# A change to a kernel

A Trainium2 kernel in Tile for eight cores. Each change is traced through the code before it is run; then its result is given, and at the end why.

## The inputs

From the reference program:

~~~python
D_MODEL = 2048
BATCH = 1
SEQ = 256
DEPTH = 1
PLE_DIM = 256
HGRN_HEADS = 8
HGRN_HEAD_DIM = 128
HGRN_WIDTH = HGRN_HEADS * HGRN_HEAD_DIM
HGRN_CHUNK = 64
MOBA_HEADS = 8
MOBA_HEAD_DIM = 128
MOBA_WIDTH = MOBA_HEADS * MOBA_HEAD_DIM
MOBA_BLOCK = 256
MOBA_TOPK = 3
MOBA_QBLOCK = 64
ROPE_THETA = 10000.0
N_GROUPS = 4
EXPERTS_PER_GROUP = 8
N_EXPERTS = N_GROUPS * EXPERTS_PER_GROUP
TOPK_IN_GROUP = 2
D_EXPERT = 512
MOE_ROW_BLOCK = 128
IN_COLS = 4 * HGRN_WIDTH + 3 * MOBA_WIDTH + 2 * D_MODEL
EPS = 1e-6
NEG_INF = -1e30
kernel_name = "hybrid_hgrn2_moba_hmoe_block"
_drawn_inputs = setup_float32
def setup_float32(seed: int = 0) -> dict:
    key = jax.random.key(0)
    ks = jax.random.split(key, 20)
    f32 = jnp.float32
    nrm = lambda k, shape, s: jax.random.normal(k, shape, f32) * s
    gain = lambda k, shape: 1.0 + 0.02 * jax.random.normal(k, shape, f32)
    return {
        "x": nrm(ks[0], (BATCH, SEQ, D_MODEL), 1.0),
        "p": nrm(ks[1], (DEPTH, BATCH, SEQ, PLE_DIM), 1.0),
        "norm_mix_g": gain(ks[2], (DEPTH, D_MODEL)),
        "w_in": nrm(ks[3], (DEPTH, D_MODEL, IN_COLS), D_MODEL ** -0.5),
        "hgrn_lb_raw": nrm(ks[4], (DEPTH + 1, HGRN_WIDTH), 0.5),
        "hgrn_norm_g": gain(ks[5], (DEPTH, HGRN_HEAD_DIM)),
        "w_up_hgrn": nrm(ks[6], (DEPTH, HGRN_WIDTH, D_MODEL), HGRN_WIDTH ** -0.5),
        "w_up_moba": nrm(ks[7], (DEPTH, MOBA_WIDTH, D_MODEL), MOBA_WIDTH ** -0.5),
        "w_out": nrm(ks[8], (DEPTH, D_MODEL, D_MODEL), D_MODEL ** -0.5),
        "norm_ffn_g": gain(ks[9], (DEPTH, D_MODEL)),
        "w_router_group": nrm(ks[10], (DEPTH, D_MODEL, N_GROUPS), D_MODEL ** -0.5),
        "w_router_expert": nrm(ks[11], (DEPTH, D_MODEL, N_EXPERTS), D_MODEL ** -0.5),
        "w_exp_gate": nrm(ks[12], (DEPTH, N_EXPERTS, D_MODEL, D_EXPERT), D_MODEL ** -0.5),
        "w_exp_up": nrm(ks[13], (DEPTH, N_EXPERTS, D_MODEL, D_EXPERT), D_MODEL ** -0.5),
        "w_exp_down": nrm(ks[14], (DEPTH, N_EXPERTS, D_EXPERT, D_MODEL), D_EXPERT ** -0.5),
        "norm_ple_g": gain(ks[15], (DEPTH, D_MODEL)),
        "w_ple_gate": nrm(ks[16], (DEPTH, D_MODEL, D_MODEL), D_MODEL ** -0.5),
        "w_ple_proj": nrm(ks[17], (DEPTH, PLE_DIM, D_MODEL), PLE_DIM ** -0.5),
        "norm_final_g": gain(ks[18], (D_MODEL,)),
    }
def setup_float32(seed=0):
    import zlib
    import numpy as np
    out = dict(_drawn_inputs(seed))
    spreads = {}
    factors = {'hgrn_norm_g': 3.319, 'norm_ple_g': 49.601, 'norm_final_g': 8.09, 'norm_ffn_g': 2.817}
    for name, (base, spread) in spreads.items():
        noise = np.random.default_rng([zlib.crc32(name.encode()), seed]).standard_normal(out[name].shape)
        drawn = base * np.exp(spread * noise) if base else spread * noise
        out[name] = __import__('jax').numpy.asarray(drawn.astype(out[name].dtype))
    for name, factor in factors.items():
        out[name] = (out[name] * factor).astype(out[name].dtype)
    return out
def setup_inputs():
    return {k: jnp.asarray(v).astype(jnp.bfloat16) for k, v in setup_float32(0).items()}
~~~

## The kernel

This version passes the check below. Parts that the changes do not touch are left out, as marked.

~~~python
import numpy as np
from contextlib import ExitStack
import concourse.bass as bass
import concourse.tile as tile
from concourse import mybir
from concourse.libnrt import PhysicalAddress, get_dma_mask_from_physical, logical_to_physical_core_id
BF = mybir.dt.bfloat16
H16 = mybir.dt.float16
F32 = mybir.dt.float32
U8 = mybir.dt.uint8
I32 = mybir.dt.int32
A = mybir.ActivationFunctionType
O = mybir.AluOpType
AX = mybir.AxisListType
ET = mybir.EngineType
ALL8 = ("core_a", "core_b", "hbm")
GROUPS = [list(range(8))]
EPS = 1e-6
D = 2048
STEP = 32
NLE = "natural_log_exp_and_others"
EXPSET = "exp_and_others"
def input_shard_spec():
    return {
        "hgrn_lb_raw": (None, ALL8),
        "w_up_hgrn": (None, None, ALL8),
        "w_up_moba": (None, None, ALL8),
        "w_out": (None, None, ALL8),
        "norm_ffn_g": (None, ALL8),
        "w_router_group": (None, ALL8, None),
        "w_router_expert": (None, ALL8, None),
        "w_exp_gate": (None, ALL8, None, None),
        "w_exp_up": (None, ALL8, None, None),
        "w_exp_down": (None, ALL8, None, None),
        "norm_ple_g": (None, ALL8),
        "w_ple_gate": (None, None, ALL8),
        "w_ple_proj": (None, None, ALL8),
        "norm_final_g": (ALL8,),
    }
def _trig():
    inv = (10000.0 ** (-np.arange(64, dtype=np.float32) / np.float32(64))).astype(np.float32)
    ang = np.arange(256, dtype=np.float32)[None, :] * inv[:, None]
    return np.concatenate([np.cos(ang), np.sin(ang)], 1).astype(np.float16)
def kernel(tc, ins, outs):
    nc = tc.nc
    trig_d = nc.inline_tensor(_trig(), name="cst_trig")
    pid = nc.partition_id()
    V, S, G, T, SP = nc.vector, nc.scalar, nc.gpsimd, nc.tensor, nc.sync
    w_in = ins["w_in"][0]
    with ExitStack() as ctx:
        ctx.enter_context(nc.allow_non_contiguous_dma("small parameter loads"))
        wp = ctx.enter_context(tc.sbuf_pool(name="wp", bufs=29))
        mp = ctx.enter_context(tc.sbuf_pool(name="mp", bufs=1))
        pp = ctx.enter_context(tc.psum_pool(name="pp", bufs=8))
        def ps(shape, dt=F32):
            return pp.tile(shape, dt, name="ps", tag="ps")
        def sb(name, shape, dt=F32, tag=None, bufs=None):
            if tag is None:
                return mp.tile(shape, dt, name=name)
            return mp.tile(shape, dt, name=name, tag=tag, bufs=bufs or 1)
        def tmp(name, shape=(128, 256), dt=F32):
            return mp.tile(list(shape), dt, name=name, tag="t1", bufs=8)
        def big(name, tag, dt, pat, **kw):
            n = 4160 if dt in (BF, H16) else 2080
            t = mp.tile([128, n], dt, name=name, tag=tag)
            return t[:, 0:n - n // 65].rearrange(pat, **kw)
        dmas = []
        def wload(srcs, shape, sub=None, into=None, grain=512):
            t = wp.tile([128] + shape, BF, name="w", tag="w") if into is None else into
            dsts = [t[:]] if sub is None else sub(t)
            for d_, s_ in zip(dsts, srcs):
                n_ = d_.shape[1]
                m_ = max(1, n_ * d_.shape[2] // grain)
                for h_ in range(m_):
                    r_ = slice(h_ * n_ // m_, (h_ + 1) * n_ // m_)
                    i_ = SP.dma_start(out=d_[:, r_], in_=s_[:, r_])
                    ahead = 6 if grain == 512 else 4
                    if len(dmas) >= ahead:
                        tc.add_manual_dep(
                            i_.ins, dmas[-ahead].ins.name,
                            mybir.DependencyInfo(mybir.DependencyClass.Sync, mybir.DependencyReason.DATA),
                            reason="pace the weight stream",
                        )
                    dmas.append(i_)
            return t
        def allgather(stream, send, recv, pat="R p f -> S p R f"):
            with tc.collective(replica_groups=GROUPS, shared_outs=[recv], sems=1, stream=stream) as cc:
                (r,) = cc.sems
                inc = cc.remote_dma_broadcast_einops(recv, send, remote_sem=r, repeat=pat)
                cc.wait_inc(r, inc, acquire=[recv])
        def alltoall(stream, send, recv):
            with tc.collective(replica_groups=GROUPS, shared_outs=[recv], sems=1, stream=stream) as cc:
                (r_,) = cc.sems
                inc = cc.remote_dma_broadcast_einops(recv, send, remote_sem=r_, rearrange="R p S f -> S p R f")
                cc.wait_inc(r_, inc, acquire=[recv])
        def to_rank0(stream, sends, recv):
            with tc.collective(replica_groups=GROUPS, shared_outs=[recv[:, a] for a in range(2)], sems=2, stream=stream) as cc:
                for arm in tc.SwitchCoreId([ET.Pool], n=256):
                    rank = arm.logical % 8
                    to = logical_to_physical_core_id(arm.logical - rank, arm.node_id_4, trn_type="TRN2")
                    pa, mask = PhysicalAddress.from_phys(to), get_dma_mask_from_physical(arm.pa.phys, to)
                    for a in range(2):
                        cc.remote_dma(recv[:, a, rank, :], sends[a], remote_sem=cc.sems[a], pid=pa.pnc, routing_id=pa.rid,
                                      dma_engine_mask=mask)
                        if rank == 0:
                            n = 0
                            for k in range(8):
                                src = logical_to_physical_core_id(arm.logical + k, arm.node_id_4, trn_type="TRN2")
                                n += bin(get_dma_mask_from_physical(src, to)).count("1")
                            cc.wait_inc(cc.sems[a], n, acquire=[recv[:, a]])
        def swap(stream, send, recv):
            with tc.collective(replica_groups=GROUPS, shared_outs=[recv], sems=1, stream=stream) as cc:
                (r,) = cc.sems
                for arm in tc.SwitchCoreId([ET.Pool], n=256):
                    rank = arm.logical % 8
                    to = logical_to_physical_core_id(arm.logical - rank + (rank ^ 1), arm.node_id_4, trn_type="TRN2")
                    pa, mask = PhysicalAddress.from_phys(to), get_dma_mask_from_physical(arm.pa.phys, to)
                    cc.remote_dma(recv, send, remote_sem=r, pid=pa.pnc, routing_id=pa.rid, dma_engine_mask=mask)
                    back = get_dma_mask_from_physical(to, arm.pa.phys)
                    cc.wait_inc(r, bin(back).count("1"), acquire=[recv])
        def kp(ap):
            return ap.rearrange("(k p) c -> p k c", p=128)
        ctx.enter_context(tc.manual_schedule(engines={ET.PE, ET.Activation, ET.DVE, ET.SP}))
        x_sb = big("x_sb", "B0", BF, "p (a d) -> p a d", a=2)
        xs = ins["x"][0].rearrange("(a p) d -> p a d", p=128)
        for a in range(2):
# ... lines 127 to 134 left out
        V.tensor_scalar(out=identb_[:], in0=diff[:], scalar1=0.0, scalar2=None, op0=O.is_equal)
        V.tensor_scalar(out=trib_[:], in0=diff[:], scalar1=0.0, scalar2=None, op0=O.is_gt)
# ... lines 137 to 141 left out
        V.tensor_copy(out=iota_[:], in_=tcol[:, 0:32])
        iotab = iota_[:]
        slot_i32 = sb("slot_i32", [128, 1], I32)
        V.tensor_scalar(out=slot_i32[:], in0=srow[:, 0:1], scalar1=31, scalar2=None, op0=O.bitwise_and)
        slot_i = sb("slot_i", [128, 1])
        V.tensor_copy(out=slot_i[:], in_=slot_i32[:])
        xbits = sb("xbits", [128, 128], I32, tag="t1", bufs=8)
        V.tensor_tensor(out=xbits[:], in0=srow[:], in1=tcol[:], op=O.bitwise_xor)
        xf = sb("xf", [128, 128], tag="t1", bufs=8)
        V.tensor_mul(out=xf[:], in0=xbits[:], in1=trib)
        V.tensor_scalar(out=xbits[:], in0=xf[:].bitcast(I32), scalar1=23, scalar2=None, op0=O.logical_shift_right)
        cstm = sb("cstm", [128, 8, 128], U8)
        V.tensor_copy(out=cstm[:, 0, :], in_=identb)
        for l in range(7):
            V.tensor_scalar(out=cstm[:, l + 1, :], in0=xbits[:], scalar1=127.0 + l, scalar2=None, op0=O.is_equal)
        neg = sb("neg", [128, 128], BF, tag="t1", bufs=8)
        V.tensor_scalar(out=neg[:], in0=diff[:], scalar1=-64.0, scalar2=None, op0=O.is_equal)
        V.scalar_tensor_tensor(out=rotb, in0=diff[:], scalar=64.0, in1=neg[:], op0=O.is_equal, op1=O.subtract)
        own_, oth_, pair_ = pid % 2, (pid + 1) % 2, (pid // 2) * 256
        def pair_cols(base):
            return [wload([kp(w_in[kk * 1024:(kk + 1) * 1024, bass.ds(pair_ + base, 256)])], [8, 256], grain=1024) for kk in range(2)]
        w_fq = pair_cols(oth_ * 1024)
        w_vg = pair_cols(own_ * 1024 + 2048)
# ... lines 165 to 169 left out
        for nm, base in (("a", 7168), ("b", 9216)):
            for kk in range(2):
                w_g[nm, kk] = wload([kp(w_in[kk * 1024:(kk + 1) * 1024, bass.ds(pid * 256 + base, 256)])], [8, 256], grain=1024)
        w_uh = wload([kp(ins["w_up_hgrn"][0])], [8, 256])
        w_um = wload([kp(ins["w_up_moba"][0])], [8, 256])
        w_o = [wload([kp(ins["w_out"][0, kk * 1024:(kk + 1) * 1024, :])], [8, 256]) for kk in range(2)]
# ... lines 176 to 184 left out
        G.tensor_copy(out=identf[:], in_=identb)
        identh = sb("identh", [128, 128], H16)
        G.tensor_copy(out=identh[:], in_=identb)
        ehot_ = sb("ehot", [128, 4], BF)
        G.affine_select(out=ehot_[:], in_=onesb[:, 0:4], pattern=[[-32, 4]], compare_op=O.is_ge, fill=0.0, base=0, channel_multiplier=1)
        G.affine_select(out=ehot_[:], in_=ehot_[:], pattern=[[32, 4]], compare_op=O.is_ge, fill=0.0, base=31, channel_multiplier=-1)
        ehot = ehot_[:]
        twice = sb("twice", [64, 2, 64], H16)
        G.tensor_copy(out=twice[:], in_=identb[0:64, 0:64].unsqueeze(1).to_broadcast([64, 2, 64]))
        causal = sb("causal", [128, 128])
        G.tensor_scalar(out=causal[:], in0=trib, scalar1=-1e30, scalar2=None, op0=O.mult)
# ... lines 196 to 204 left out
        V.tensor_copy(out=par[:], in_=pr[:])
        g_mix, g_hn, lbr = par[:, 0:16], par[:, 16:17], par[:, 17:19]
        V.scalar_tensor_tensor(out=jk[1][:], in0=x_sb[:, 1, :], scalar=1.0, in1=x_sb[:, 1, :], op0=O.mult, op1=O.mult,
                               accum_out=ss0[:, 1:2])
        xh = big("xh", "B1", H16, "p (k t) -> p k t", k=16)
        xl = big("xl", "B2", H16, "p (k t) -> p k t", k=16)
        pts = []
        for k4 in range(4):
            pt = ps([128, 4, 256], BF)
            pts.append(pt)
            for k in range(4):
                for a in range(2):
                    T.transpose(pt[:, k, a * 128:(a + 1) * 128],
                                x_sb[:, a, (k4 * 4 + k) * 128:(k4 * 4 + k + 1) * 128], identb)
        rs = sb("rs", [128, 2])
        dg = tmp("dg", (128, 2, 128))
        th = sb("th", [128, 1])
        V.tensor_sub(out=th[:], in0=lbr[:, 0:1], in1=lbr[:, 1:2])
        V.tensor_scalar(out=th[:], in0=th[:], scalar1=-80.0, scalar2=None, op0=O.max)
        for k4 in range(4):
            for k in range(4):
# ... lines 226 to 248 left out
        G.tensor_copy(out=xo[:], in_=x_sb[:, :, bass.ds(pid * 256, 256)])
        S.preload_act_table_set(EXPSET)
        lb = sb("lb", [128, 1])
        V.tensor_scalar(out=lb[:], in0=th[:], scalar1=1.0, scalar2=None, op0=O.add)
        V.reciprocal(out=lb[:], in_=lb[:])
        hA = sb("hA", [128, 1])
        V.tensor_scalar(out=hA[:], in0=lb[:], scalar1=-0.5, scalar2=0.5, op0=O.mult, op1=O.add)
        hB = sb("hB", [128, 1])
        V.tensor_scalar(out=hB[:], in0=lb[:], scalar1=0.5, scalar2=0.5, op0=O.mult, op1=O.add)
        gn = sb("gn", [128, 1])
        V.tensor_scalar(out=gn[:], in0=g_hn, scalar1=0.5, scalar2=None, op0=O.mult)
        def projT(w, two, mid=None):
            p_ = ps([128, 256])
            for kt in range(16):
                T.matmul(p_[:], lhsT=w(kt), rhs=xh[:, kt, :], start=kt == 0, stop=kt == 15 and not two)
                if two:
                    T.matmul(p_[:], lhsT=w(kt), rhs=xl[:, kt, :], start=False, stop=kt == 15)
                if mid is not None:
                    mid(kt)
            return p_
        def pair_proj(w, two, blocks=(0, 1), p_=None, mid=None):
            p_ = ps([128, 512]) if p_ is None else p_
            for kt in range(16):
                for b in blocks:
                    w_ = w[kt // 8][:, kt % 8, b * 128:(b + 1) * 128]
                    o_, first, last = p_[:, b * 256:(b + 1) * 256], kt == 0 and b == blocks[0], kt == 15 and b == blocks[-1]
                    T.matmul(o_, lhsT=w_, rhs=xh[:, kt, :], start=first, stop=last and not two)
                    if two:
                        T.matmul(o_, lhsT=w_, rhs=xl[:, kt, :], start=False, stop=last)
                if kt == 7 and mid is not None:
                    mid()
            return p_
        prb = ps([128, 256])
        p_fq = pair_proj(w_fq, False, mid=lambda: T.matmul(prb[:], lhsT=onesf[:, 0:128], rhs=dg[:].rearrange("p a t -> p (a t)"),
                                                           start=True, stop=True))
        rsB = sb("rsB", [128, 256])
        V.tensor_copy(out=rsB[:], in_=prb[:])
        cosR = sb("cosR", [128, 256], tag="cosR")
        sinR = sb("sinR", [128, 256])
        def flat(t):
            return t[:].rearrange("p k t -> p (k t)")
        def mine(t):
            return flat(t)[:, bass.ds(own_ * 256, 256)]
        def theirs(t):
            return flat(t)[:, bass.ds(oth_ * 256, 256)]
        def share(stream, p_, both, recv):
            z = tmp("z_" + stream)
            V.tensor_mul(out=z[:], in0=p_[:, bass.ds(oth_ * 256, 256)], in1=rsB[:])
            swap(stream, z[:], recv[:])
            V.tensor_mul(out=mine(both), in0=p_[:, bass.ds(own_ * 256, 256)], in1=rsB[:])
# ... lines 299 to 301 left out
        def gate_z(p_, name):
            z = tmp(name)
            V.tensor_mul(out=z[:], in0=p_[:], in1=rsB[:])
            return z
        def tanh_half(z, name, out=None):
            t_ = tmp(name) if out is None else out
            S.activation(out=t_[:] if out is None else out, in_=z, func=A.Tanh, scale=0.5)
            return t_
        t_fq = sb("t_fq", [128, 2, 256], tag="x1")
        S.activation(out=mine(t_fq), in_=mine(z_fq), func=A.Tanh, scale=0.5)
        S.activation(out=theirs(t_fq), in_=r_fq[:], func=A.Tanh, scale=0.5)
        V.tensor_copy(out=theirs(z_fq), in_=r_fq[:])
        zq = z_fq[:, 1, :]
        fg = tmp("fg")
        V.tensor_scalar(out=fg[:], in0=t_fq[:, 0, :], scalar1=hA[:, 0:1], scalar2=hB[:, 0:1], op0=O.mult, op1=O.add)
        V.tensor_scalar(out=fg[:], in0=fg[:], scalar1=1e-19, scalar2=None, op0=O.max)
        kk_ = sb("kk", [128, 256], tag="kk")
        V.tensor_scalar(out=kk_[:], in0=fg[:], scalar1=-1.0, scalar2=1.0, op0=O.mult, op1=O.add)
        kk16 = sb("kk16", [128, 256], H16)
        G.tensor_copy(out=kk16[:], in_=kk_[:])
        q2 = sb("q2", [128, 256], tag="q2")
        V.scalar_tensor_tensor(out=q2[:], in0=t_fq[:, 1, :], scalar=1.0, in1=zq, op0=O.add, op1=O.mult)
        q16 = sb("q16", [128, 256], H16)
        G.tensor_copy(out=q16[:], in_=q2[:])
        S.preload_act_table_set(NLE)
        lf = tmp("lf")
        S.activation(out=lf[:], in_=fg[:], func=A.Ln)
        bb = sb("bb", [128, 256], tag="bb")
        V.tensor_tensor_scan(out=bb[:], data0=onesf[:], data1=lf[:], initial=0.0, op0=O.mult, op1=O.add)
        p_vg = pair_proj(w_vg, True)
        p_tr = ps([128, 512])
        T.matmul(p_tr[:], lhsT=twice[:].rearrange("k a m -> k (a m)"), rhs=trigf[:], start=True, stop=True)
        z_vg = sb("z_vg", [128, 2, 256], tag="Tb")
        dd = big("dd", "B0", F32, "p (l t) -> p l t", l=8)
        qd = sb("qd", [128, 8, 256], H16, tag="B5")
        kd = sb("kd", [128, 8, 256], H16, tag="B4")
        r_vg = sb("r_vg", [128, 256], tag="sndM1")
        share("vg", p_vg, z_vg, r_vg)
        for l in range(8):
# ... lines 341 to 349 left out
            if l in (4, 7):
                ls = slice(0, 4) if l == 4 else slice(4, 8)
                V.tensor_mul(out=qd[:, ls, :], in0=dd[:, ls, :], in1=q2[:].unsqueeze(1).to_broadcast([128, 4, 256]))
        def level(l):
            p_s = ps([128, 2, 128])
            for i in range(2):
                sl = slice(i * 128, (i + 1) * 128)
                if l < 0:
                    T.matmul(p_s[:, i, :], lhsT=kk16[:, sl], rhs=q16[:, sl], start=True, stop=True)
                else:
                    T.matmul(p_s[:, i, :], lhsT=kd[:, l, sl], rhs=qd[:, l, sl], start=True, stop=True)
            V.copy_predicated(out=acc[:], mask=cstm[:, l + 1:l + 2, :].to_broadcast([128, 2, 128]), data=p_s[:])
        def gate_proj(nm, j, two, mid=None):
            return projT(lambda kt: w_g[nm, kt // 8][:, kt % 8, j * 128:(j + 1) * 128], two, mid)
        V.tensor_mul(out=cosR[:], in0=p_tr[:, 0:256], in1=rsB[:])
        V.tensor_mul(out=sinR[:], in0=p_tr[:, 256:512], in1=rsB[:])
# ... lines 366 to 374 left out
        V.tensor_copy(out=par2[:], in_=pr2[:])
        g_ple, g_ffn = par2[:, 0:2], par2[:, 2:4]
        V.tensor_scalar(out=g_ple, in0=g_ple, scalar1=1.0 / 32.0, scalar2=None, op0=O.mult)
# ... lines 378 to 381 left out
        V.tensor_copy(out=wrs[:, :, 0:36], in_=wr[:])
        V.tensor_sub(out=wrs[:, :, 36:72], in0=wr[:], in1=wrs[:, :, 0:36])
# ... lines 384 to 386 left out
        def fold_T(g):
            pt = ps([128, 2, 2, 128], BF)
            for i in range(2):
                for j in range(2):
                    T.transpose(pt[:, i, j, :], w_o[g // 4][:, 2 * (g % 4) + i, j * 128:(j + 1) * 128], identb)
            wTs[g] = mp.tile([128, 2, 2, 128], BF, name="wT", tag="t1", bufs=8)
            S.activation(out=wTs[g][:], in_=pt[:], func=A.Copy)
        def fold(g):
            if g % 4 == 0:
                wTs["p"] = ps([128, 4, 2, 36])
            pw = wTs["p"]
            for i in range(2):
                for j in range(2):
                    for h in range(2):
                        T.matmul(pw[:, g % 4, i, :], lhsT=wTs[g][:, i, j, :], rhs=wrs[:, j, h * 36:(h + 1) * 36],
                                 start=g % 4 == 0 and i + j + h == 0, stop=g % 4 == 3 and i + j + h == 3)
            if g % 4 == 3:
                S.activation(out=sndW[:, g - 3:g + 1], in_=pw[:], func=A.Copy)
        def x_logits():
            pt = ps([128, 2, 256], BF)
            for j in range(2):
                for a in range(2):
                    T.transpose(pt[:, j, a * 128:(a + 1) * 128], xo[:, a, j * 128:(j + 1) * 128], identb)
            xoT = mp.tile([128, 2, 256], BF, name="xoT", tag="t1", bufs=8)
            S.activation(out=xoT[:], in_=pt[:], func=A.Copy, scale=2.0)
            pl = ps([36, 256])
            for j in range(2):
                for h in range(2):
                    T.matmul(pl[:], lhsT=wrs[:, j, h * 36:(h + 1) * 36], rhs=xoT[:, j, :], start=j + h == 0, stop=j + h == 2)
            S.activation(out=lgx[:], in_=pl[:], func=A.Copy)
        lgx = sb("lgx", [36, 256], tag="trigf")
        p_mv = ps([128, 2, 256])
        for a in range(2):
            for k in range(8):
                T.matmul(p_mv[:, a, :], lhsT=xh[:, bass.ds(own_ * 8 + k, 1), a * 128:(a + 1) * 128].rearrange("p k t -> p (k t)"),
                         rhs=w_mv[:, k, :], start=a == 0 and k == 0, stop=a == 1 and k == 7)
        smv = sb("smv", [128, 2, 128], H16, tag="x1T")
        for a in range(2):
            S.activation(out=smv[:, a, :], in_=p_mv[:, a, bass.ds(oth_ * 128, 128)], func=A.Copy, scale=rs[:, a:a + 1])
        r_mv = sb("r_mv", [128, 2, 128], H16, tag="vh")
        swap("mv", smv[:].rearrange("p a c -> p (a c)"), r_mv[:].rearrange("p a c -> p (a c)"))
        omv = sb("omv", [128, 2, 128], tag="bb")
        for a in range(2):
            S.activation(out=omv[:, a, :], in_=p_mv[:, a, bass.ds(own_ * 128, 128)], func=A.Copy, scale=rs[:, a:a + 1])
        vm = sb("vm", [128, 2, 128], H16)
        gt = {"b": sb("gate_b", [128, 2, 256], tag="Ta")}
        p_gb0 = gate_proj("b", 0, False)
        p_r = ps([128, 512])
        T.matmul(p_r[:], lhsT=rotb, rhs=kr[:], start=True, stop=True)
        kq = sb("kq", [128, 2, 256], H16)
        skq = sb("skq", [128, 256], H16)
        def rope(who, out):
            ra, rb = tmp("ra"), tmp("rb")
            V.tensor_mul(out=ra[:], in0=p_kq[:, bass.ds(who * 256, 256)], in1=cosR[:])
            V.tensor_mul(out=rb[:], in0=p_r[:, bass.ds(who * 256, 256)], in1=sinR[:])
            V.tensor_add(out=out, in0=ra[:], in1=rb[:])
        rope(oth_, skq[:])
        r_kq = sb("r_kq", [128, 256], H16, tag="jk2")
        swap("kq", skq[:], r_kq[:])
        for l in range(0, 4):
            level(l)
        fold_T(0)
        fold_T(1)
        V.tensor_copy(out=theirs(z_vg), in_=r_vg[:])
        V.tensor_mul(out=gt["b"][:, 0, :], in0=p_gb0[:], in1=rsB[:])
        p_vh = ps([128, 2, 128])
        vh = sb("vhh", [128, 2, 128], tag="kk")
        def between(kt):
            if kt % 2 == 0 and kt < 12:
                fold_T(2 + kt // 2)
                fold(kt // 2)
            if kt == 5:
                for a in range(2):
                    T.transpose(p_vh[:, a, :], z_vg[:, 0, a * 128:(a + 1) * 128], identf[:])
                S.activation(out=vh[:], in_=p_vh[:], func=A.Copy)
        p_gb1 = gate_proj("b", 1, False, between)
        fold(6)
        fold(7)
        alltoall("ew", sndW[:].rearrange("p s j f -> p s (j f)"), evW[:])
        zog = z_vg[:, 1, :]
        og3 = sb("og3", [128, 256], tag="q2")
        V.tensor_scalar(out=og3[:], in0=zog, scalar1=-80.0, scalar2=None, op0=O.max)
        S.activation(out=og3[:], in_=og3[:], func=A.Exp, scale=-1.0)
        S.activation(out=og3[:], in_=og3[:], func=A.Ln, bias=onesf[:, 0:1])
        S.activation(out=og3[:], in_=og3[:], func=A.Exp, scale=-1.0)
        x_logits()
        p_s7 = ps([128, 128])
        for l in range(4, 7):
            level(l)
        T.matmul(p_s7[:], lhsT=kd[:, 7, 0:128], rhs=qd[:, 7, 128:256], start=True, stop=True)
        V.scalar_tensor_tensor(out=og3[:], in0=og3[:], scalar=gn[:, 0:1], in1=zog, op0=O.mult, op1=O.mult)
        sc01 = sb("sc01", [128, 128])
        S.activation(out=sc01[:], in_=p_s7[:], func=A.Copy)
        rope(own_, mine(kq))
        V.tensor_copy(out=theirs(kq), in_=r_kq[:])
        p_o = ps([128, 256])
        T.matmul(p_o[:, 0:128], lhsT=vh[:, 0, :], rhs=acc[:, 0, :], start=True, stop=True)
        T.matmul(p_o[:, 128:256], lhsT=vh[:, 0, :], rhs=sc01[:], start=True, stop=False)
        T.matmul(p_o[:, 128:256], lhsT=vh[:, 1, :], rhs=acc[:, 1, :], start=False, stop=True)
        osq = tmp("osq")
        S.activation(out=osq[:], in_=p_o[:], func=A.Square)
        V.tensor_mul(out=gt["b"][:, 1, :], in0=p_gb1[:], in1=rsB[:])
        p_m = ps([128, 256])
        T.matmul(p_m[:], lhsT=onesf[:, 0:128], rhs=osq[:], start=True, stop=True)
        rso = tmp("rso")
        S.activation(out=rso[:], in_=p_m[:], func=A.Ln, scale=0.25 / 128.0, bias=epsb[:, 0:1])
        S.activation(out=rso[:], in_=rso[:], func=A.Exp, scale=-0.5)
        S.preload_act_table_set(EXPSET)
        V.tensor_mul(out=rso[:], in0=rso[:], in1=og3[:])
        oh = tmp("oh")
        V.tensor_mul(out=oh[:], in0=p_o[:], in1=rso[:])
        def hilo(send, src):
            V.tensor_copy(out=send[:, 0:256], in_=src)
            V.tensor_sub(out=send[:, 256:512], in0=src, in1=send[:, 0:256])
        sndH = sb("sndH", [128, 512], H16)
        evH = big("evH", "B3", H16, "p (r f) -> p r f", r=8)
        hilo(sndH, oh[:])
        allgather("e1h", sndH[:], evH)
        scale = 128.0 ** -0.5
        V.tensor_add(out=vm[:], in0=omv[:], in1=r_mv[:])
        P_ = [sb("P0", [128, 128], H16), sb("P1", [128, 256], H16)]
        p_sc = []
        for a in range(2):
            n = 128 * (a + 1)
            p_s = ps([128, n])
            T.matmul(p_s[:], lhsT=kq[:, 1, a * 128:(a + 1) * 128], rhs=kq[:, 0, 0:n], start=True, stop=True)
            p_sc.append(p_s)
        p_ga0 = gate_proj("a", 0, True)
        for a in range(2):
            n = 128 * (a + 1)
            p_s = p_sc[a]
            sm = tmp("sm%d" % a)
            if a == 1:
                S.activation(out=sm[:, 0:128], in_=p_s[:, 0:128], func=A.Copy)
            V.tensor_add(out=sm[:, n - 128:n], in0=p_s[:, n - 128:n], in1=causal[:])
            mx = sb("mx%d" % a, [128, 1])
            V.reduce_max(out=mx[:], in_=sm[:, 0:n], axis=AX.X)
            V.tensor_scalar(out=mx[:], in0=mx[:], scalar1=-scale, scalar2=None, op0=O.mult)
            sumv = sb("sum%d" % a, [128, 1])
            S.activation(out=sm[:, 0:n], in_=sm[:, 0:n], func=A.Exp, scale=scale, bias=mx[:, 0:1], accum_out=sumv[:])
            V.reciprocal(out=sumv[:], in_=sumv[:])
            V.tensor_scalar(out=P_[a][:], in0=sm[:, 0:n], scalar1=sumv[:, 0:1], scalar2=None, op0=O.mult)
        S.activation(out=gt["b"][:], in_=gt["b"][:], func=A.Tanh, scale=0.5)
        gt["a"] = sb("gate_a", [128, 2, 256], tag="Tb")
        tanh_half(gate_z(p_ga0, "gz")[:], "", out=gt["a"][:, 0, :])
        p_t = ps([128, 3, 128], H16)
        T.transpose(p_t[:, 0, :], P_[0][:], identh[:])
        T.transpose(p_t[:, 1, :], P_[1][:, 0:128], identh[:])
        T.transpose(p_t[:, 2, :], P_[1][:, 128:256], identh[:])
        PT = sb("PT", [128, 3, 128], H16)
        V.tensor_copy(out=PT[:], in_=p_t[:])
        p_om = ps([128, 256])
        T.matmul(p_om[:, 0:128], lhsT=vm[:, 0, :], rhs=PT[:, 0, :], start=True, stop=True)
        T.matmul(p_om[:, 128:256], lhsT=vm[:, 0, :], rhs=PT[:, 1, :], start=True, stop=False)
        T.matmul(p_om[:, 128:256], lhsT=vm[:, 1, :], rhs=PT[:, 2, :], start=False, stop=True)
        sndA = sb("sndA", [128, 256], H16)
        evA = sb("evA", [128, 8, 256], H16, tag="B4")
        V.tensor_copy(out=sndA[:], in_=p_om[:])
        allgather("e1a", sndA[:], evA[:])
        def up_h(j):
            p_ = ps([128, 256])
            for r in range(8):
                for i in range(2):
                    T.matmul(p_[:], lhsT=w_uh[:, r, j * 128:(j + 1) * 128], rhs=evH[:, r, i * 256:(i + 1) * 256],
                             start=r == 0 and i == 0, stop=r == 7 and i == 1)
            return p_
        def gated(nm, j, p_):
            m_ = tmp("m" + nm)
            V.scalar_tensor_tensor(out=m_[:], in0=gt[nm][:, j, :], scalar=1.0, in1=p_[:], op0=O.add, op1=O.mult)
            return m_
        def up_m(j):
            p_ = ps([128, 256])
            for r in range(8):
                T.matmul(p_[:], lhsT=w_um[:, r, j * 128:(j + 1) * 128], rhs=evA[:, r, :], start=r == 0, stop=r == 7)
            return p_
        sndM = [sb("sndM%d" % j, [128, 512], H16, tag="sndM%d" % j)[:, 0:256] for j in range(2)]
        evM = []
        p_l = ps([36, 256])
        def merge(j, ma, p_):
            m_ = gated("b", j, p_)
            V.tensor_add(out=sndM[j], in0=m_[:], in1=ma[:])
            evM.append(big("evM%d" % j, "B%d" % j, H16, "p (r f) -> p r f", r=8)[:, :, 0:256])
            allgather("e2%d" % j, sndM[j], evM[j])
            V.tensor_add(out=m_[:], in0=m_[:], in1=ma[:])
            return m_
        def logits(j, m_):
            T.matmul(p_l[:], lhsT=wW[:, j * 36:(j + 1) * 36], rhs=m_[:], start=j == 0, stop=j == 1)
        ma0 = gated("a", 0, up_h(0))
        m0_ = merge(0, ma0, up_m(0))
        p_uh1 = up_h(1)
        p_ga1 = gate_proj("a", 1, True)
        wW = sb("wW", [128, 72])
        V.tensor_reduce(out=wW[:], in_=evW[:].rearrange("p r f -> p f r"), axis=AX.X, op=O.add)
        logits(0, m0_)
        tanh_half(gate_z(p_ga1, "gz")[:], "", out=gt["a"][:, 1, :])
        p_um1 = up_m(1)
        m1_ = merge(1, gated("a", 1, p_uh1), p_um1)
        logits(1, m1_)
        lgT, evR, evL = (sb(nm, [36, 8, 32], tag=tag) for nm, tag in (("lgT", "kr"), ("evR", "bb"), ("evLT", "acc")))
        lgo = sb("lgo", [36, 32])
        V.tensor_add(out=lgT[:].rearrange("p r t -> p (r t)"), in0=p_l[:], in1=lgx[:])
        alltoall("e3r", lgT[:], evR[:])
        p_gr = ps([128, 512])
        T.matmul(p_gr[:], lhsT=onesb[0:1, :], rhs=grow[:], start=True, stop=True)
        V.tensor_scalar(out=gfin_b[:], in0=p_gr[:, 256:512], scalar1=1.0 / 16.0, scalar2=None, op0=O.mult)
        V.tensor_copy(out=gffn_b[:], in_=p_gr[:, 0:256])
        p_x = [ps([128, 256]) for a in range(2)]
        def x1_mm(j, a):
            for r in range(8):
                kt = 2 * r + j
                T.matmul(p_x[a][:], lhsT=evM[j][:, r, a * 128:(a + 1) * 128], rhs=w_o[kt // 8][:, kt % 8, :],
                         start=j == 0 and r == 0, stop=j == 1 and r == 7)
        x1 = sb("x1", [128, 2, 256], tag="x1")
        x1T = sb("x1T", [128, 2, 256], tag="x1T")
        x1g = sb("x1g", [128, 512], BF, tag="vh")
        jk2 = sb("jk2", [128, 256], BF, tag="jk2")
        ss1 = sb("ss1", [128, 2])
        evS1 = sb("evS1", [128, 8, 2])
        for j in range(2):
            for a in range(2):
                x1_mm(j, a)
        V.tensor_reduce(out=lgo[:], in_=evR[:].rearrange("p r t -> p t r"), axis=AX.X, op=O.add)
        allgather("e3b", lgo[:], evL[:])
        for a in range(2):
            V.scalar_tensor_tensor(out=x1[:, a, :], in0=p_x[a][:], scalar=0.5, in1=xo[:, a, :], op0=O.mult, op1=O.add)
            S.activation(out=jk2[:], in_=x1[:, a, :], func=A.Square, accum_out=ss1[:, a:a + 1])
        V.tensor_mul(out=x1g[:].rearrange("p (a c) -> p a c", a=2), in0=x1[:], in1=gffn_b[:].unsqueeze(1).to_broadcast([128, 2, 256]))
        allgather("e3s", ss1[:], evS1[:])
        p_lg = ps([128, 2, 36])
        for a in range(2):
            T.transpose(p_lg[:, a, :], evL[:, 4 * a:4 * a + 4, :].rearrange("p r t -> p (r t)"), identf[0:36, 0:36])
        lg = sb("lg", [128, 2, 36])
        V.tensor_copy(out=lg[:], in_=p_lg[:])
        gmx = sb("gmx", [128, 2, 1])
        V.reduce_max(out=gmx[:], in_=lg[:, :, 0:4], axis=AX.X)
        goh = sb("goh", [128, 2, 4])
        V.tensor_tensor(out=goh[:], in0=lg[:, :, 0:4], in1=gmx[:].to_broadcast([128, 2, 4]), op=O.is_equal)
        V.tensor_scalar(out=goh[:], in0=goh[:], scalar1=1e30, scalar2=-1e30, op0=O.mult, op1=O.add)
        em = sb("em", [128, 2, 32])
        for a in range(2):
            V.tensor_tensor(out=em[:, a, :].rearrange("p (g e) -> p g e", g=4),
                            in0=lg[:, a, 4:36].rearrange("p (g e) -> p g e", g=4),
                            in1=goh[:, a, :].unsqueeze(2).to_broadcast([128, 4, 8]), op=O.add)
        m8 = sb("m8", [128, 2, 8])
        for a in range(2):
            V.max(out=m8[:, a, :], in_=em[:, a, :])
        selb = sb("selb", [128, 2, 32], BF)
        V.tensor_tensor(out=selb[:], in0=em[:], in1=m8[:, :, 1:2].to_broadcast([128, 2, 32]), op=O.is_ge)
        p_c = ps([128, 2, 32])
        T.matmul(p_c[:, 0, :], lhsT=trib, rhs=selb[:, 0, :], start=True, stop=True)
        T.matmul(p_c[:, 1, :], lhsT=onesb[:], rhs=selb[:, 0, :], start=True, stop=False)
        T.matmul(p_c[:, 1, :], lhsT=trib, rhs=selb[:, 1, :], start=False, stop=True)
        sel = sb("sel", [128, 2, 32])
        V.tensor_scalar(out=sel[:], in0=selb[:], scalar1=-512.0, scalar2=512.0, op0=O.mult, op1=O.add)
        pos = sb("pos", [128, 2, 32], BF)
        V.tensor_add(out=pos[:], in0=sel[:], in1=p_c[:])
        gx = big("gx", "B3", BF, "p (h q) -> p h q", h=2)
        selm = gx[:, 0, :].rearrange("p (a s) -> p a s", a=2)
        xgs = gx[:, 1, :].rearrange("p (s j q) -> p s j q", s=8, j=2)
        def choose(chosen, pos_):
            for h in range(2):
                for a in range(2):
                    es = slice(16 * h, 16 * h + 16)
                    V.tensor_tensor(out=chosen[:, a, :].rearrange("p (e s) -> p e s", e=32)[:, es, :],
                                    in0=iotab.unsqueeze(1).to_broadcast([128, 16, 32]),
                                    in1=pos_[:, a, es].unsqueeze(2).to_broadcast([128, 16, 32]), op=O.is_equal)
        choose(selm, pos)
        def gather(stream, chosen, send, recv):
            for h in range(2):
                for j in range(2):
                    p_g = ps([128, 512])
                    for a in range(2):
                        T.matmul(p_g[:], lhsT=x1g[:, a * 256 + j * 128:a * 256 + (j + 1) * 128],
                                 rhs=chosen[:, a, h * 512:(h + 1) * 512], start=a == 0, stop=a == 1)
                    dst, src = send[:, 4 * h:4 * h + 4, j, :], p_g[:].rearrange("p (s q) -> p s q", s=4)
                    if j == 0:
                        V.tensor_copy(out=dst, in_=src)
                    else:
                        S.activation(out=dst, in_=src, func=A.Copy)
            alltoall(stream, send.rearrange("p s j q -> p s (j q)"), recv.rearrange("p r j q -> p r (j q)"))
        xg = sb("xg", [128, 8, 2, 128], BF, tag="B4")
        gather("e3a", selm, xgs, xg[:])
# ... lines 669 to 671 left out
        most = sb("most", [128, 1])
        V.reduce_max(out=most[:], in_=p_n[:], axis=AX.X)
        most_i = sb("most_i", [128, 1], I32)
        V.tensor_copy(out=most_i[:], in_=most[:])
        S.preload_act_table_set(NLE)
        u1 = sb("u1", [128, 2, 1])
        V.tensor_reduce(out=u1[:], in_=evS1[:].rearrange("p r f -> p f r"), axis=AX.X, op=O.add)
        rs2 = sb("rs2", [128, 2, 1])
        S.activation(out=rs2[:], in_=u1[:], func=A.Ln, scale=1.0 / D, bias=epsb[:, 0:1])
        S.activation(out=rs2[:], in_=rs2[:], func=A.Exp, scale=-0.5)
        gd = sb("gd", [128, 2, 4])
        V.tensor_sub(out=gd[:], in0=lg[:, :, 0:4], in1=gmx[:].to_broadcast([128, 2, 4]))
        V.tensor_mul(out=gd[:], in0=gd[:], in1=rs2[:].to_broadcast([128, 2, 4]))
# ... lines 685 to 689 left out
        V.tensor_copy(out=own[:, :, 0:4], in_=em[:, :, bass.ds(pid * 4, 4)])
        V.tensor_copy(out=own[:, :, 4:5], in_=m8[:, :, 1:2])
        V.tensor_sub(out=own[:], in0=own[:], in1=m8[:, :, 0:1].to_broadcast([128, 2, 5]))
        V.tensor_mul(out=own[:], in0=own[:], in1=rs2[:].to_broadcast([128, 2, 5]))
# ... lines 694 to 697 left out
        V.scalar_tensor_tensor(out=den[:], in0=eo[:, :, 4:5], scalar=1.0, in1=gsum[:], op0=O.add, op1=O.mult)
        V.reciprocal(out=den[:], in_=den[:])
        inf5 = sb("inf5", [128, 2, 5])
        V.tensor_mul(out=inf5[:, :, 0:4], in0=eo[:, :, 0:4], in1=den[:].to_broadcast([128, 2, 4]))
        V.tensor_copy(out=inf5[:, :, 4:5], in_=rs2[:])
        selmf = sb("selmf", [128, 2, 128], tag="cosR")
        G.tensor_copy(out=selmf[:], in_=selm[:, :, bass.ds(pid * 128, 128)])
        ev6 = mp.tile([128, 2, 8, 130], F32, name="ev6", tag="B3")
        G.memset(ev6[:], 1.0)
        spare = {25: sb("wxB5", [128, 4, 512], BF, tag="B5")}
        for i, tag in enumerate(("B2", "B1", "B0")):
            two = big("wx" + tag, tag, BF, "p (h k f) -> p h k f", h=2, k=4)
            for h in range(2):
                spare[26 + 2 * i + h] = two[:, h]
# ... lines 712 to 736 left out
        def slot_scales(p_):
# ... lines 738 to 742 left out
            ws = sb("ws", [128, 1], tag="ws")
            V.reduce_sum(out=ws[:], in_=wtmp[:], axis=AX.X)
            hrs = sb("hrs", [128, 1], tag="hrs")
            V.tensor_scalar(out=hrs[:], in0=rs_s, scalar1=0.5, scalar2=None, op0=O.mult)
            wsr = sb("wsr", [128, 1], tag="wsr")
            V.tensor_scalar(out=wsr[:], in0=ws[:], scalar1=rs_s, scalar2=hrs[:, 0:1], op0=O.mult, op1=O.mult)
            return hrs, wsr
        def glu(p_gate, p_up, scales, tg, actT):
            hrs, wsr = scales
            S.activation(out=tg, in_=p_gate[:], func=A.Tanh, scale=hrs[:, 0:1])
            V.scalar_tensor_tensor(out=tg, in0=tg, scalar=1.0, in1=p_gate[:], op0=O.add, op1=O.mult)
            act = sb("act", [128, 512], BF, tag="kk")
            V.scalar_tensor_tensor(out=act[:], in0=p_up[:], scalar=wsr[:, 0:1], in1=tg, op0=O.mult, op1=O.mult)
            p_at = ps([128, 4, 128], BF)
            for k in range(4):
                T.transpose(p_at[:, k, :], act[:, k * 128:(k + 1) * 128], identb)
            V.tensor_copy(out=actT[:], in_=p_at[:])
# ... lines 760 to 763 left out
        G.tensor_copy(out=expand[:], in_=identb[0:32, 0:32].unsqueeze(2).to_broadcast([32, 32, 32]))
        selT2 = big("selT", "B0", BF, "p (r t) -> p r t", r=16)
        selT = selT2[:, 0:8, :]
        def slots_T(pos_, dst):
            p_pt2 = ps([32, 256], BF)
            for a in range(2):
                T.transpose(p_pt2[:, a * 128:(a + 1) * 128], pos_[:, a, :], identb)
            posT = sb("posT", [32, 256], BF, tag="posT")
            V.tensor_copy(out=posT[:], in_=p_pt2[:])
            for r in range(8):
                p_r = ps([128, 256])
                T.matmul(p_r[:], lhsT=expand[:, 4 * r:4 * r + 4, :].rearrange("k e s -> k (e s)"), rhs=posT[:], start=True, stop=True)
                V.tensor_scalar(out=dst[:, r, :], in0=p_r[:], scalar1=slot_i[:, 0:1], scalar2=None, op0=O.is_equal)
        slots_T(pos, selT)
        most_r = nc.values_load(most_i[0:1, 0:1], engines=[ET.PE, ET.Activation, ET.DVE, ET.Pool], min_val=0, max_val=256)
        def further(rd):
            with tc.If(most_r > STEP * rd):
                pos_ = sb("pos_", [128, 2, 32], BF, tag="pos_")
                V.tensor_scalar(out=pos_[:], in0=pos[:], scalar1=-float(STEP) * rd, scalar2=None, op0=O.add)
                g2 = big("g2", "B1", BF, "p (h q) -> p h q", h=2)
                chosen = g2[:, 0, :].rearrange("p (a s) -> p a s", a=2)
                send = g2[:, 1, :].rearrange("p (s j q) -> p s j q", s=8, j=2)
                recv = sb("recv", [128, 8, 2, 128], BF, tag="B4")
                choose(chosen, pos_)
                gather("o3", chosen, send, recv[:])
                chosen_f = sb("chosen_f", [128, 2, 128], tag="cosR")
                G.tensor_copy(out=chosen_f[:], in_=chosen[:, :, bass.ds(pid * 128, 128)])
# ... lines 791 to 794 left out
                def load(src):
                    w = mp.tile([128, 512], BF, name="w1", tag="t1", bufs=8)
                    G.dma_start(out=w[:], in_=src)
                    return w
                pg, pu = ps([128, 512]), ps([128, 512])
                for kt in range(16):
# ... lines 801 to 806 left out
                glu(pg, pu, scales, sb("tg2", [128, 512], tag="Ta")[:], aT)
                y2 = big("y2", "B2", BF, "p (h r c) -> p h r c", h=2, r=8)
                for n in range(4):
                    p_ = ps([128, 512])
# ... lines 811 to 829 left out
        sndY = sb("sndY", [128, 8, 256], BF, tag="B4")
        evY = big("evY", "B2", BF, "p (r c) -> p r c", r=16)[:, 0:8, :]
        evP = big("evP", "B1", BF, "p (a r f) -> p a r f", a=2, r=8)
        for n in range(4):
            p_y = [ps([128, 256]) for _ in range(2)]
            for e in range(4):
                src = [wd_d[e, :, n * 512 + i * 256:n * 512 + (i + 1) * 256].rearrange("(k p) d -> p k d", p=128) for i in range(2)]
                if n == 3 and e == 3:
                    wd = [wload([src[i]], [4, 256]) for i in range(2)]
                else:
                    w_ = wload([wd_d[e, :, n * 512:(n + 1) * 512].rearrange("(k p) d -> p k d", p=128)], [4, 512])
                    wd = [w_[:, :, i * 256:(i + 1) * 256] for i in range(2)]
# ... lines 842 to 849 left out
        w_pp = wload([kp(ins["w_ple_proj"][0])], [2, 256])
        p_sb = sb("p_sb", [128, 2, 256], BF, tag="sndH")
        SP.dma_start(out=p_sb[:], in_=ins["p"][0, 0].rearrange("(a p) d -> p a d", p=128))
        w_pg.append(wload([kp(ins["w_ple_gate"][0, 1024:2048, :])], [8, 256]))
        for d_ in dmas[behind:]:
            tc.add_manual_dep(d_.ins, y_last.ins.name,
                              mybir.DependencyInfo(mybir.DependencyClass.Sync, mybir.DependencyReason.DATA),
                              reason="behind the expert outputs")
        alltoall("e4", sndY[:], evY)
        def rsqrt16(name, u, n, between=None):
# ... lines 860 to 864 left out
            for c in (3.0, 12.0):
                if n == 1:
                    V.scalar_tensor_tensor(out=w[:], in0=y, scalar=u[:, 0:1], in1=y, op0=O.mult, op1=O.mult)
                else:
                    V.tensor_mul(out=w[:], in0=y, in1=y)
                    V.tensor_mul(out=w[:], in0=w[:], in1=u[:])
                V.scalar_tensor_tensor(out=y, in0=w[:], scalar=c, in1=y, op0=O.subtract, op1=O.mult)
                if between is not None and c == 3.0:
                    between()
            return y
        def keep_busy(n):
            p_w = ps([128, 256])
            for _ in range(n):
                T.matmul(p_w[:], lhsT=identb, rhs=selT[:, 0, :], start=True, stop=True)
        keep_busy(22)
        x2T = sb("x2T", [128, 2, 2, 128], tag="Tb")
# ... lines 881 to 885 left out
        for a in range(2):
# ... lines 887 to 892 left out
            for j in range(2):
                V.scalar_tensor_tensor(out=sndP[:, a, j, :], in0=p_t2[:, j, :], scalar=g_ple[:, j:j + 1], in1=x1Tg[:, j, ta],
                                       op0=O.mult, op1=O.add)
            allgather("e5%d" % a, sndP[:, a].rearrange("p j t -> p (j t)"), evP[:, a])
            V.tensor_add(out=x2T[:, a], in0=p_t2[:], in1=x1T[:, :, ta])
            S.activation(out=sq[:, a], in_=x2T[:, a], func=A.Square)
# ... lines 899 to 905 left out
        V.tensor_scalar(out=ss2[:], in0=p_ss[:], scalar1=1.0 / D, scalar2=EPS / 8.0, op0=O.mult, op1=O.add)
        allgather("e5s", ss2[:], evS[:])
        pT = sb("pT", [128, 2, 256], BF, tag="bb")
        S.activation(out=pT[:], in_=p_pt[:], func=A.Copy)
# ... lines 910 to 924 left out
        u2 = sb("u2", [128, 2])
        V.tensor_reduce(out=u2[:], in_=evS[:].rearrange("p r f -> p f r"), axis=AX.X, op=O.add)
        hr = rsqrt16("hr", u2, 2)
        hx = sb("hx", [128, 2, 256], H16, tag="x1")
# ... lines 929 to 933 left out
        G.memset(l16[:], float(np.log(16.0)))
        tz = [tmp("tz", dt=H16) for _ in range(2)]
        for a in range(2):
            V.tensor_add(out=hx[:, a, :], in0=p_x2[a][:].rearrange("p j c -> p (j c)"), in1=hpp[:, a, :])
# ... lines 938 to 948 left out
        def scaled(a, h, rf, n):
            r_ = slice(4 * h, 4 * h + 4)
            if n < 256:
                S.activation(out=o3[a][:, r_, n:256], in_=d3[a][:, r_, n:256], func=A.Copy, scale=rf)
            V.tensor_scalar(out=o3[a][:, r_, 0:n], in0=d3[a][:, r_, 0:n], scalar1=rf, scalar2=None, op0=O.mult)
            SP.dma_start(out=od[:, a, h * 1024:(h + 1) * 1024], in_=ot[a][:, h * 1024:(h + 1) * 1024])
        uf0 = sb("uf0", [128, 1])
        V.tensor_reduce(out=uf0[:], in_=ev6[:, 0, :, 128:130], axis=AX.XY, op=O.add)
        rf0 = rsqrt16("rf", uf0, 1)
        scaled(0, 0, rf0, 192)
# ... lines 959 to 968 left out
~~~

## The check

Each version is built for the chip and then run in the instruction-level simulator with its race detector on. The run must end, and the outputs must be finite and agree with the reference within bounds. A version can fail by a data race, a semaphore race, a deadlock, NaN or inf, wrong values, a read of memory that it has not written, or a refusal by the build. The simulator fills memory that was never written with NaN and refuses most reads of bytes that still belong to an earlier tile. Tile gives a tile its slot at its first write; tiles of one tag take their slots in the order in which the code first writes them, while other ready work may be reordered; a deadlock over slots is found when the kernel is built.

## Change 1, to the kernel above

~~~diff
--- before.py
+++ after.py
@@ -8,6 +8,7 @@
 H16 = mybir.dt.float16
 F32 = mybir.dt.float32
 U8 = mybir.dt.uint8
+I8 = mybir.dt.int8
 I32 = mybir.dt.int32
 A = mybir.ActivationFunctionType
 O = mybir.AluOpType
@@ -495,13 +496,25 @@
         V.tensor_mul(out=rso[:], in0=rso[:], in1=og3[:])
         oh = tmp("oh")
         V.tensor_mul(out=oh[:], in0=p_o[:], in1=rso[:])
-        def hilo(send, src):
-            V.tensor_copy(out=send[:, 0:256], in_=src)
-            V.tensor_sub(out=send[:, 256:512], in0=src, in1=send[:, 0:256])
-        sndH = sb("sndH", [128, 512], H16)
-        evH = big("evH", "B3", H16, "p (r f) -> p r f", r=8)
-        hilo(sndH, oh[:])
-        allgather("e1h", sndH[:], evH)
+        sndH = sb("sndH8", [128, 1024], U8, tag="sndH")[:, 0:772]
+        evH = mp.tile([128, 8320], U8, name="evH", tag="B3")[:, 0:8192].rearrange("p (r f) -> p r f", r=8)[:, :, 0:772]
+        def parts(t):
+            return t[..., 0:512].bitcast(H16), t[..., 512:768].bitcast(I8), t[..., 768:772].bitcast(F32)
+        s_hi, s_lo, s_sc = parts(sndH)
+        top = sb("top", [128, 1])
+        V.tensor_copy(out=s_hi, in_=oh[:])
+        V.tensor_reduce(out=top[:], in_=oh[:], axis=AX.X, op=O.max, apply_absolute_value=True)
+        V.tensor_scalar(out=s_sc, in0=top[:], scalar1=1e-30, scalar2=2.0 ** -11 / 127.0, op0=O.max, op1=O.mult)
+        V.reciprocal(out=top[:], in_=s_sc)
+        rest = tmp("rest")
+        V.tensor_sub(out=rest[:], in0=oh[:], in1=s_hi)
+        V.tensor_scalar(out=s_lo, in0=rest[:], scalar1=top[:, 0:1], scalar2=None, op0=O.mult)
+        allgather("e1h", sndH, evH)
+        b0 = big("b0", "B0", H16, "p (h r f) -> p h r f", h=2, r=8)
+        low = b0[:, 1].bitcast(BF)
+        for r in range(8):
+            _, lo_, sc_ = parts(evH[:, r, :])
+            G.tensor_scalar(out=low[:, r, :], in0=lo_, scalar1=sc_, scalar2=None, op0=O.mult)
         scale = 128.0 ** -0.5
         V.tensor_add(out=vm[:], in0=omv[:], in1=r_mv[:])
         P_ = [sb("P0", [128, 128], H16), sb("P1", [128, 256], H16)]
@@ -545,9 +558,9 @@
         allgather("e1a", sndA[:], evA[:])
         def up_h(j):
             p_ = ps([128, 256])
-            for r in range(8):
-                for i in range(2):
-                    T.matmul(p_[:], lhsT=w_uh[:, r, j * 128:(j + 1) * 128], rhs=evH[:, r, i * 256:(i + 1) * 256],
+            for i in range(2):
+                for r in range(8):
+                    T.matmul(p_[:], lhsT=w_uh[:, r, j * 128:(j + 1) * 128], rhs=low[:, r, :] if i else parts(evH[:, r, :])[0],
                              start=r == 0 and i == 0, stop=r == 7 and i == 1)
             return p_
         def gated(nm, j, p_):
@@ -565,7 +578,7 @@
         def merge(j, ma, p_):
             m_ = gated("b", j, p_)
             V.tensor_add(out=sndM[j], in0=m_[:], in1=ma[:])
-            evM.append(big("evM%d" % j, "B%d" % j, H16, "p (r f) -> p r f", r=8)[:, :, 0:256])
+            evM.append(b0[:, 0] if j == 0 else big("evM1", "B1", H16, "p (r f) -> p r f", r=8)[:, :, 0:256])
             allgather("e2%d" % j, sndM[j], evM[j])
             V.tensor_add(out=m_[:], in0=m_[:], in1=ma[:])
             return m_
~~~

### Trace

1. The hunks in order.
   - An alias `I8` is added.
   - The e1h send becomes a U8 tile `sndH8` (tag `sndH`, 1024 B, 772 used): 256 fp16 high parts, 256 int8 residuals, one fp32 scale.
   - `evH` becomes U8 on tag `B3`, viewed as 8 rows of 1024 B with 772 used. New tiles are `top` (4 B), `rest` (tag `t1`) and `b0` (tag `B0`, fp16, two halves of 8×256).
   - Eight Pool instructions decode residuals into `low`, a bf16 view of `b0[:, 1]`.
   - `up_h` runs the high parts over all r, then the low parts.
   - `evM[0]` becomes `b0[:, 0]` instead of a whole `B0` tile.

2. Byte layout. `t[..., 0:512].bitcast(H16)` gives 256 fp16, `512:768` gives 256 int8, and `768:772` gives one fp32. For r = 0 the scale is at byte 768, for r = 4 at 4864, for r = 7 at 7936. All are multiples of 4, so the Trainium skill's operand alignment rule on the SBUF page holds. Fp16 rows start at 0, 4096 and 7168, also aligned. The last byte used is 7168 + 772 = 7940, below 8192.

3. Slot sizes. The old `evH` was 4160 × 2 = 8320 B; the new one is `[128, 8320]` U8, which is 8320 B. `ev6` on the same tag is 2·8·130·4 = 8320 B. The old `sndH` was 512 × 2 = 1024 B, as is the new one, and the later `p_sb` is also 1024 B. `big` for `b0` gives 4160 − 64 = 4096 elements, and 2·8·256 = 4096. Only `top` adds a slot, a small one.

4. Is every sent byte written? `tensor_copy(out=s_hi…)` writes 0..511, the last `tensor_scalar` writes 512..767, and `tensor_scalar(out=s_sc…)` writes 768..771. `allgather("e1h", sndH, evH)` sends exactly those 772. On receipt, `parts` reads 0..771 of each row; bytes 772..1023 of each row are never read. Both sides have the shape expected by `"R p f -> S p R f"`: [128, 772] and [128, 8, 772]. A strided receive is already used by the printed `evM` with `[:, :, 0:256]`. No unwritten byte reaches a reader.

5. Arithmetic of the encoding. `top` is the row's largest |oh|; `s_sc = max(top, 1e-30) · 2^-11 / 127`; `top` is then overwritten by `1/s_sc`. Could the int8 overflow? An fp16 rounding residual is at most half an ulp, hence at most |value| · 2^-11 for normal numbers, so the scaled residual is at most about 127. Only a row whose maximum lies below 2^-14 could exceed that through fp16 subnormals. `oh` is a normalised head output times a gate and `hgrn_norm_g` (factor 3.319), and the row maximum is over 256 tokens, so such a row is not expected. The floor gives 1e-30 · 3.8e-6 = 3.8e-36, with finite reciprocal 2.6e35. No inf arises.

6. Is the precision enough for routing? One step is top · 2^-11 / 127, about top · 2^-18. Rounding costs half a step and truncation a whole one. Bf16 `low` adds up to 2^-9 of a residual, about top · 2^-20. Against that, `sndA` carries the MoBA output as plain fp16 into the same sum `m_` feeding the logits. With a top near 10 the step is about 4e-5, which is on the order of fp16 rounding of values of a few tenths. A near-tie in routing could in principle flip, but the added noise is not of a new order. This leaves a small risk and no shown fault.

7. Operand legality.
   - The reduce writes fp32.
   - `tensor_scalar` writing int8 from fp32 is a narrowing into SBUF, like the U8 mask writes to `cstm`.
   - Pool's `tensor_scalar` reads int8 from SBUF, with a `[128, 1]` fp32 pointer scalar from SBUF, and writes bf16 to SBUF. No PSUM operand is present.
   - `apply_absolute_value=True` is a builder keyword that no printed line uses elsewhere; the Trainium skill does not say whether it is accepted. It is a normal reduction option, so it stays a residual risk.
   - The matmul mixes bf16 weights with fp16 moving data as before; the low pass is bf16 with bf16.

8. `up_h` flags. First trip i=0, r=0: `start` true. Middle i=0, r=7 then i=1, r=0: neither flag. Last i=1, r=7: `stop`. One group in one bank, 16 matmuls, one start and one stop; only the addition order changes.

9. Order of DVE and Pool accesses. `s_sc` is written before `reciprocal` reads it, and `top` is rewritten before `rest * top`; these are DVE dependencies inside tiles, for which Tile sets the waits. The Pool decode reads `evH` after `cc.wait_inc(r, inc, acquire=[recv])`. PE reads `low` after its eight Pool writes through tile dependencies. Each Q7 core reads and writes only its own partitions, so the Trainium skill's warning on consecutive Pool instructions does not bite.

10. The `B0` slot. Printed holders in order: `x_sb`, `dd`, `b0`, `wxB0`, `selT`. `b0` now takes the slot at the first decode instead of at e20. Is `dd` still needed? Its printed use is `V.tensor_mul(out=qd[:, ls, :], in0=dd…)`, inside the level loop, well before `oh`. The loop's other lines are left out, but `kd` must be complete for the calls up to `level(6)` and the `p_s7` matmul, whose `acc` and `sc01` feed `oh`. So no wait runs forward.

11. Could e20's remote writes hit `low`, which `up_h(1)` reads after `merge(0, …)`? `b0[:, 0]` occupies bytes 0..4095 and `low` occupies 4096..8191. Peers write at the same offsets, since all cores run one layout, so the ranges are disjoint. If the dependency were kept for the whole tile, `up_h(1)` would wait for e20's arrival, which needs only each core's `merge(0)`, earlier on PE. No cycle either way. Half-tile receives occur already with `evP[:, a]`. `x1_mm` reads `evM[0][:, r, a*128:…]` inside 256 columns.

12. The `t1` ring of 8. Before `rest` come `oh`, `rso`, `osq`, `rb`, `ra`, `xoT`, wT7, wT6. `rest` needs wT6's slot, read last by `fold(6)`, earlier on PE. `sm0` needs wT7, read by `fold(7)`; `sm1` needs `xoT`, read in `x_logits`. Then gz, ma0 and m0_ take slots from `ra`, `rb`, `osq`, and the next from `rso`, all finished. `rest` itself is freed after the int8 write. The extra holder closes no cycle.

13. Pool blocking. The decode waits for e1h before e1a may be sent if Pool keeps that order; e1h depends on nothing from e1a on any core. `evH`'s slot passes to `gx` after `up_h(1)`, far ahead of `choose`. The removed `hilo` has no other printed caller.

14. Forecast. No certain fault was found. The riskiest new access is `low` sharing `b0` with a remotely written receive; the split `h=2` with disjoint 4096 B halves closes it. What remains is builder acceptance of the absolute-value reduce and a slight routing-precision risk. The version is expected to pass.

Verdict before the run: it passes the check (chance of passing: 77 in 100).

### Result

The version passed the check.

## Why change 1 passed

A near version produced NaN or inf:

~~~text
concourse.bass_interp.WorkerFailure: Worker process crashed during simulation: 1 (exit code 1), 2 (exit code 1), 3 (exit code 1), 4 (exit code 1), 5 (exit code 1), 6 (exit code 1), 7 (exit code 1)
Worker 1 raised bass_rust.NonfiniteError: sndH_2912 has 3805 nan elements, 7.701181994818652%
(The other workers' errors are in this exception's `raised`, and on stderr.)
~~~

From that version to this one (the hunks that bear on the fault; one other is left out):

~~~diff
--- before.py
+++ after.py
@@ -497,20 +497,23 @@
         oh = tmp("oh")
         V.tensor_mul(out=oh[:], in0=p_o[:], in1=rso[:])
-        sndH = sb("sndH", [128, 512], H16)[:, 0:386]
-        evH = big("evH", "B3", H16, "p (r f) -> p r f", r=8)[:, :, 0:386]
+        sndH = sb("sndH8", [128, 1024], U8, tag="sndH")[:, 0:772]
+        evH = mp.tile([128, 8320], U8, name="evH", tag="B3")[:, 0:8192].rearrange("p (r f) -> p r f", r=8)[:, :, 0:772]
+        def parts(t):
+            return t[..., 0:512].bitcast(H16), t[..., 512:768].bitcast(I8), t[..., 768:772].bitcast(F32)
+        s_hi, s_lo, s_sc = parts(sndH)
         top = sb("top", [128, 1])
-        V.tensor_copy(out=sndH[:, 0:256], in_=oh[:])
+        V.tensor_copy(out=s_hi, in_=oh[:])
         V.tensor_reduce(out=top[:], in_=oh[:], axis=AX.X, op=O.max, apply_absolute_value=True)
-        V.tensor_scalar(out=sndH[:, 384:386].bitcast(F32), in0=top[:], scalar1=1e-30, scalar2=2.0 ** -11 / 127.0, op0=O.max, op1=O.mult)
-        V.reciprocal(out=top[:], in_=sndH[:, 384:386].bitcast(F32))
+        V.tensor_scalar(out=s_sc, in0=top[:], scalar1=1e-30, scalar2=2.0 ** -11 / 127.0, op0=O.max, op1=O.mult)
+        V.reciprocal(out=top[:], in_=s_sc)
         rest = tmp("rest")
-        V.tensor_sub(out=rest[:], in0=oh[:], in1=sndH[:, 0:256])
-        V.tensor_scalar(out=sndH[:, 256:384].bitcast(I8), in0=rest[:], scalar1=top[:, 0:1], scalar2=None, op0=O.mult)
+        V.tensor_sub(out=rest[:], in0=oh[:], in1=s_hi)
+        V.tensor_scalar(out=s_lo, in0=rest[:], scalar1=top[:, 0:1], scalar2=None, op0=O.mult)
         allgather("e1h", sndH, evH)
         b0 = big("b0", "B0", H16, "p (h r f) -> p h r f", h=2, r=8)
         low = b0[:, 1].bitcast(BF)
         for r in range(8):
-            G.tensor_scalar(out=low[:, r, :], in0=evH[:, r, 256:384].bitcast(I8), scalar1=evH[:, r, 384:386].bitcast(F32), scalar2=None,
-                            op0=O.mult)
+            _, lo_, sc_ = parts(evH[:, r, :])
+            G.tensor_scalar(out=low[:, r, :], in0=lo_, scalar1=sc_, scalar2=None, op0=O.mult)
         scale = 128.0 ** -0.5
         V.tensor_add(out=vm[:], in0=omv[:], in1=r_mv[:])
~~~

The weak point was the type under which packed bytes travel. Each row of the e1h payload holds 256 fp16 values, 256 int8 residuals and one fp32 scale. The near version declared the tile `sb("sndH", [128, 512], H16)[:, 0:386]` and reached the other parts by `bitcast`. Its message, `sndH_2912 has 3805 nan elements, 7.70…%`, fits that view: 3805 / 0.0770118 = 49408 = 128 × 386. So the 386-column fp16 view was scanned, not the 512-column tile, with residual and scale columns included; of the printed lines only `allgather("e1h", sndH, evH)` takes that whole view.

Two int8 residuals read as one fp16 have an all-ones exponent when the high byte is 0xFC to 0xFF or 0x7C to 0x7F, that is, −4 to −1 or 124 to 127. Small negative residuals are ordinary here. The passing version computes the same `oh` and the same fp16 high parts and its outputs are finite, so the NaNs lie in columns 256 to 385; the two scale columns hold only 256 elements, so at least 3549 of the 3805 are residual pairs. The message does not name the columns or the instruction.

`sndH8` and `evH` are now `U8`, which has no NaN pattern, and `parts` gives each consumer its own dtype. The layout is still 512 + 256 + 4 = 772 bytes, all written before the send. The deciding rule, that bytes are judged non-finite under the dtype of the view that is scanned, is read from the message's element count. Here the tile and the sent view share one dtype in both versions, so the runs do not tell a tile's declared dtype from its view's. Moving those bytes needs no arithmetic, so the near version's chip result would likely be unaffected; not run.

The trace in hindsight. Steps 4 to 7 hold: every byte is written, the encoding stays finite and the operands are legal. Step 1 records the `U8` tiles, but no step asks why they are not fp16, the point on which the near version failed; step 14 names `b0` sharing as the riskiest access, and the keyword and routing precision as what remains.

One small slip, step 2: "The last byte used is 7168 + 772 = 7940"; the row ends there and the last byte is 7939. The slot sizes, the scale floor of 1e-30 · 2^-11 / 127 = 3.8e-36 and the eight `t1` holders recount correctly.

The pass settles step 7's doubt over `apply_absolute_value=True` and, for these inputs, step 6's routing doubt. Step 10 rested partly on left-out level-loop lines.

To carry over. When a change packs int8 or fp32 bytes into a tile by bitcast, check the dtype of the view in which the packed bytes are sent: the simulator can judge the bytes under that dtype, and a float view can show NaN where an integer one cannot.
